# A change to a kernel

A Trainium2 kernel in raw Bass. Each change is traced through the code before it is run; then its result is given, and at the end why.

## The inputs

From the reference program:

~~~python
D_MODEL = 1024
BATCH = 1
SEQ = 256
DEPTH = 2
DEC_BATCH = 1
DEC_SEQ = 256
PAST_LEN = 128
GRID_W = 64
D_FF = 2816
N_EVEN = (DEPTH + 1) // 2
N_ODD = DEPTH // 2
EPS = 1e-6
POOL_WIDTH = D_MODEL // 2
POOL_GROUPS = 4
POOL_GROUP_W = POOL_WIDTH // POOL_GROUPS
POOL_WINDOWS = (2, 4, 8, 16)
HYENA_WIDTH = D_MODEL // 2
HYENA_BANDS = 16
HYENA_EMB = 1 + 2 * HYENA_BANDS
HYENA_FILTER_HIDDEN = 64
HYENA_SHORT = 3
HYENA_MOD_SHIFT = 0.05
HYENA_DECAY_TARGET = 1e-2
HYENA_FAST_DECAY_PCT = 0.3
HYENA_SLOW_DECAY_PCT = 1.5
AB_IN = POOL_WIDTH + 3 * HYENA_WIDTH
AB_OUT = POOL_WIDTH + HYENA_WIDTH
N_HEADS = 16
HEAD_DIM = D_MODEL // N_HEADS
NA_MAX_ROWS = 8
NA_COLS = 16
kernel_name = "hybrid_pool_hyena_natten_encoder"
~~~

The reference program's inputs, by name, type and shape:

~~~text
x_prompt: float32 [1, 256, 1024]
x_sample: float32 [1, 256, 1024]
norm_g: float32 [2, 3, 1024]
ffn_w_gate: float32 [2, 2, 1024, 2816]
ffn_w_up: float32 [2, 2, 1024, 2816]
ffn_w_down: float32 [2, 2, 2816, 1024]
w_in_ab: float32 [1, 1024, 2048]
pool_w: float32 [1, 4, 128, 128]
pool_scale: float32 [1, 512]
short_w: float32 [1, 3, 1536]
short_b: float32 [1, 1536]
filt_w1: float32 [1, 33, 64]
filt_b1: float32 [1, 64]
filt_w2: float32 [1, 64, 64]
filt_b2: float32 [1, 64]
filt_w3: float32 [1, 64, 64]
filt_b3: float32 [1, 64]
filt_freq: float32 [1, 64]
filt_w_out: float32 [1, 64, 1024]
filt_deltas: float32 [1, 1024]
hyena_bias: float32 [1, 512]
w_out_ab: float32 [1, 1024, 1024]
w_qkv: float32 [1, 1024, 3072]
q_norm_g: float32 [1, 64]
k_norm_g: float32 [1, 64]
rpb: float32 [1, 16, 15, 31]
w_o: float32 [1, 1024, 1024]
~~~

## The kernel

This version passes the check below. Parts that the changes do not touch are left out, as marked.

~~~python
from contextlib import ExitStack
import numpy as np
import concourse.bass as bass
from concourse import mybir
F32 = mybir.dt.float32
F32R = mybir.dt.float32r
ACT = mybir.ActivationFunctionType
ALU = mybir.AluOpType
AX = mybir.AxisListType
P = 128
D = 1024
KD = D // P
# ... lines 13 to 16 left out
TOK = NSEQ * SEQ
# ... lines 18 to 29 left out
KH = HW // P
# ... lines 31 to 39 left out
PI_C = float(np.float32(TWO_PI - PI_A - PI_B))
SIN_MAX = 3.1415925
C_ID, C_HEAD, C_EPS, C_T, C_MASK, C_ALL = 0, 128, 130, 131, 133, 197
V_NORM, V_PSCALE, V_SW, V_SB, V_GQ, V_GK, V_B1, V_FREQ, V_ALL = 0, 48, 52, 88, 100, 101, 102, 105, 106
LEAD = 384
# ... lines 45 to 52 stand in the diff
        self.units, self.groups = iters * slots, iters * slots
    def unit(self, i, j):
        return self.unit0 + self.per * i + j
    def group(self, i, j):
        return self.group0 + self.per * i + j
PARTS = ((0, 3), (6, 4), (14, 4))
PARTS_AT_B = 2 * PARTS[0][1] + 1 + KD // 2
SUMS, EVACS_DOWN = 4, 6
RAW_SETS, RAW_BUFS = 3, 7
B_S1, B_A11, B_A12, B_S3, B_A22, B_S2, B_S4 = range(RAW_BUFS)
# ... lines 63 to 68 left out
PRODUCTS = (Product(B_A11, None, H_B11, "X", True, 0), Product(B_S1, 0, H_T1, "Z", True, 0),
# ... lines 70 to 72 left out
class Up:
    kind, nblocks, evacs, kb = "up", 4, 2, KD // 2
    def __init__(self, ffn, part, n):
        first, half = PARTS[part]
        self.ffn, self.part, self.half = ffn, part, half
        self.odd, self.k, self.first, self.last = n % 2, n // 2, part == 0 and n == 0, n == 2 * half - 1
        self.tile = first + n // 2 + half * self.odd
        self.tiles = KF * ffn + first + n
        self.pair = KF // 2 * ffn + first // 2 + n // 2
class Down:
    kind, nblocks, evacs = "down", 7, EVACS_DOWN
    def __init__(self, ffn, part, pair):
        self.ffn, self.part, self.pair = ffn, part, pair
        self.first, self.half = PARTS[part]
# ... lines 87 to 92 left out
        self.bank = ({"Y": 4, "Z": 5, "X": 6, "W": 7} if pair % 2 == 0 else {"Y": 0, "Z": 1, "X": 2, "W": 3})
class Run:
    def __init__(self, name, ffns, shift):
        self.name, self.steps = name, []
        for f in ffns:
            ups = [[Up(f, part, n) for n in range(2 * half)] for part, (_, half) in enumerate(PARTS)]
            self.steps += ups[0]
            for part in range(len(PARTS)):
                self.steps += ups[part + 1][:1] if part + 1 < len(PARTS) else []
                self.steps += [Down(f, part, pair) for pair in range(KD // 2)]
                self.steps += ups[part + 1][1:] if part + 1 < len(PARTS) else []
        self.blocks, self.groups = [], 0
        for t, st in enumerate(self.steps):
            before = self.steps[t - 1] if t else None
# ... lines 107 to 113 stand in the diff
        return self.unit0 + step.block0 + n
    def evac(self, step, n):
        return self.group0 + step.group + n
def plan():
    phases = [Run("run0", (0,), 2), Phase("w_in", KH, 4), Phase("w_out", 2, 4), Run("run1", (1, 2), 1),
              Phase("qkv", PAIRS, 3), Phase("w_o", 2, 4), Run("run2", (3,), 2)]
    unit, group, uses, set_uses, set_downs = 0, 0, [0] * 4, [0] * RAW_SETS, [0] * RAW_SETS
    for n, ph in enumerate(phases):
        ph.unit0, ph.group0, ph.uses0 = unit, group, list(uses)
        unit += ph.units
        group += ph.groups
        if isinstance(ph, Run):
            for st in ph.steps:
                set_uses[st.set] += 1
# ... lines 128 to 133 left out
        ph.before = phases[n - 1] if n else None
        ph.next = phases[n + 1] if n + 1 < len(phases) else None
    return phases
def build_trunk(nc, a, y_prompt, y_sample):
    phases = plan()
# ... lines 139 to 142 left out
    wg, wu, wd = a["ffn_w_gate"], a["ffn_w_up"], a["ffn_w_down"]
    w_in, w_out, w_qkv, w_o = a["w_in_ab"], a["w_out_ab"], a["w_qkv"], a["w_o"]
    bias_dram = nc.dram_tensor("bias_by_column", [GRID_W, HEADS, DR * GRID_W], F32).ap()
    with ExitStack() as ctx:
        def sb(name, shape, dt=F32, where=ctx):
            return where.enter_context(nc.sbuf_tensor(name, shape, dt))
        def sem(name):
            return ctx.enter_context(nc.semaphore(name))
        sb("lead", [P, LEAD // 4])
        x = sb("x", [P, KD, TOK])
        xh = sb("xh", [P, KD, TOK], F32R)
        xl = sb("xl", [P, KD, TOK], F32R)
# ... lines 155 to 160 left out
        rbc = sb("rbc", [P, TOK])
        sqacc = sb("sqacc", [P, TOK])
        sqtmp = sb("sqtmp", [P, 2, TOK])
        ga = [sb(f"ga{s}", [P, TOK]) for s in range(2)]
        ua = [sb(f"ua{s}", [P, TOK]) for s in range(2)]
# ... lines 166 to 170 left out
        seed = small[:, 4 * P + 8:4 * P + 16]
# ... lines 172 to 181 left out
        rest, hsh, hsl, he, ho = region([
            ("rest", [P, RAW_SETS * RAW_BUFS - 8, 4 * P]), ("hsh", [P, KD // 2, 7, SEQ], F32R),
            ("hsl", [P, KD // 2, 7, SEQ], F32R), ("he", [P, 3, SEQ]), ("ho", [P, 5, SEQ])])
        def weights(st, buf, n=1):
            at = RAW_BUFS * st.set + buf
            return area[:, at:at + n, 0:st.kb * P] if at + n <= 8 else rest[:, at - 8:at - 8 + n, 0:st.kb * P]
# ... lines 188 to 221 left out
            ("oh", [P, KD, TOK], F32R), ("ol", [P, KD, TOK], F32R), ("rsum", [P, 2, 2]), ("nmax", [P, 2, 2]),
            ("rq", [P, TT, 2]), ("rk", [P, TOK])])
        wh, wl = wh + [wh2], wl + [wl2]
        pair_bank = {b: ctx.enter_context(nc.psum_tensor(f"bank{b}{b + 1}", [P, 2, TOK], F32)) for b in (0, 4)}
        single = {b: ctx.enter_context(nc.psum_tensor(f"bank{b}", [P, TOK], F32)) for b in (2, 3, 6, 7)}
# ... lines 227 to 234 stand in the diff
        step_in = [[sem(f"step_in{s}{half}") for half in range(2)] for s in range(RAW_SETS)]
        mix_in, toep_in, braw_in = sem("mix_in"), sem("toep_in"), sem("braw_in")
        high, low, unit_done, evac = sem("high"), sem("low"), sem("unit_done"), sem("evac")
        xh_done, xl_done, sq_done, acc_done = sem("xh_done"), sem("xl_done"), sem("sq_done"), sem("acc_done")
        mean_mm, std_done, rbc_done, mean_of_done = sem("mean_mm"), sem("std_done"), sem("rbc_done"), sem("mean_of_done")
        silu_done, gr_done, tsum, hh_done, hl_done = (sem("silu_done"), sem("gr_done"), sem("tsum"), sem("hh_done"),
                                                      sem("hl_done"))
        f_mm, f_step, f_sin = sem("f_mm"), sem("f_step"), sem("f_sin")
        f_clamp, pv_mm = sem("f_clamp"), sem("pv_mm")
        dec_done, filt_mm, filt_done = sem("dec_done"), sem("filt_mm"), sem("filt_done")
        conv_done, tap_done, u_done, ut_mm, ut_done = (sem("conv_done"), sem("tap_done"), sem("u_done"), sem("ut_mm"),
                                                       sem("ut_done"))
        pad_done, win_step, pooled = sem("pad_done"), sem("win_step"), sem("pooled")
        kf_mm, kf_odd, kf_done, u_mm, uo_done = sem("kf_mm"), sem("kf_odd"), sem("kf_done"), sem("u_mm"), sem("uo_done")
        wide_done, prod_done, sum_done, spec_done = (sem("wide_done"), sem("prod_done"), sem("sum_done"),
                                                     sem("spec_done"))
        mix_mm, inv_mm, gated = sem("mix_mm"), sem("inv_mm"), sem("gated")
        pool_ah, pool_al, conv_ah, conv_al = sem("pool_ah"), sem("pool_al"), sem("conv_ah"), sem("conv_al")
        s_mm, s_used, mx_done, exp_done, rs_done, p_done = (sem("s_mm"), sem("s_used"), sem("mx_done"), sem("exp_done"),
                                                            sem("rs_done"), sem("p_done"))
        t_mm, t_done, oh_done, ol_done = sem("t_mm"), sem("t_done"), sem("oh_done"), sem("ol_done")
        sqq_done, sqk_done, heads_done = sem("sqq_done"), sem("sqk_done"), sem("heads_done")
        q_mean, q_std, rq_done, k_mean, k_std, rk_done = (sem("q_mean"), sem("q_std"), sem("rq_done"), sem("k_mean"),
                                                          sem("k_std"), sem("rk_done"))
        kn_done, v_mm, vs_done = sem("kn_done"), sem("v_mm"), sem("vs_done")
        qh_done, ql_done, kh_done, kl_done = sem("qh_done"), sem("ql_done"), sem("kh_done"), sem("kl_done")
        mask_done, gqk_done, y_out = sem("mask_done"), sem("gqk_done"), sem("y_out")
        block = ctx.enter_context(nc.Block())
        def settle(eng):
            eng.wait_ge(low, LOW_CREDIT)
# ... lines 265 to 274 left out
                return w_qkv[bass.ds(j * KD + i, 1)]
            return (w_out if ph.name == "w_out" else w_o)[bass.ds(4 * i + j, 1)]
        @block.sync
        def _(sp):
            def bring_x(n):
# ... lines 280 to 289 stand in the diff
            def bring_half(st, half):
                if st.kind == "up":
                    src = (wu if half else wg)[st.ffn, st.tile]
                else:
                    src = wd[st.ffn, st.d[half], :, st.first * P:(st.first + 2 * st.half) * P]
                sp.dma_start(weights(st, B_A21 if half else B_A11, 2), src.rearrange("p (b c) -> p b c", b=2))\
                  .then_inc(step_in[st.set][half], 16)
            def bring_copies(st):
                size = st.half * P
                sp.dma_start(weights(st, B_S1)[:, 0, :],
                             wd[st.ffn, st.d[1], :, st.first * P:st.first * P + size]).then_inc(copy_in[st.set], 16)
                src = wd[st.ffn, st.d[0], :, st.first * P:st.first * P + 2 * size]
                sp.dma_start(weights(st, B_S2, 2), src.rearrange("p (b c) -> p b c", b=2)).then_inc(copy_in[st.set], 16)
            def run(ph):
# ... lines 304 to 315 stand in the diff
                    elif ph.before:
                        sp.wait_ge(unit_done, ph.before.unit0 + (5 if ph.before.name == "w_o" else 3) + UNIT_CREDIT)
                        if st.set == 0:
                            sp.wait_ge(low, ph.unit0 - 1 + LOW_CREDIT)
                    for half in range(2):
                        bring_half(st, half)
                    if st.kind == "down" and st.by_transfer:
                        bring_copies(st)
            def load(ph, i):
                for j in range(ph.per):
                    if isinstance(i, int) and i == 0 and isinstance(ph.before, Run):
                        sp.wait_ge(low, ph.unit0 - (14 if j < 3 else 7) + LOW_CREDIT)
                    else:
                        sp.wait_ge(low, ph.unit(i, j) - 2 + LOW_CREDIT)
# ... lines 330 to 351 left out
                return ph, i, j + 2
            if last:
                return ph.next, 0, j + 2 - ph.per
            return ph, i + 1, j + 2 - ph.per
        def block_high(act, run, v):
# ... lines 357 to 364 stand in the diff
                which = PRODUCTS[n].sums
                if st.by_transfer:
                    act.wait_ge((sum_s1, sum_s2, sum_s3, sum_s4)[which], 16 * (st.number + 1))
                else:
                    act.wait_ge(sums, SUMS * st.number + (1, 2, 4, 3)[which])
            if v >= 4:
                act.wait_ge(unit_done, run.unit0 + v - 3 + UNIT_CREDIT)
            elif run.before:
                act.wait_ge(unit_done, run.unit0 - 1 + v // 2 + UNIT_CREDIT)
            at = v % 4 * (KD // 2)
            buf = B_A11 + n if st.kind == "up" else PRODUCTS[n].buf
            act.activation(whr[:, at:at + st.kb, :].rearrange("p k c -> p (k c)"), weights(st, buf)[:, 0, :],
                           ACT.Copy).then_inc(high, 1)
        def block_low(dve, run, v):
            st, n = run.blocks[v]
            dve.wait_ge(high, run.unit0 + v + 1)
            at = v % 4 * (KD // 2)
            buf = B_A11 + n if st.kind == "up" else PRODUCTS[n].buf
            dve.tensor_tensor(wlr[:, at:at + st.kb, :].rearrange("p k c -> p (k c)"), weights(st, buf)[:, 0, :],
                              whr[:, at:at + st.kb, :].bitcast(F32).rearrange("p k c -> p (k c)"),
                              ALU.subtract).then_inc(low, 1)
        def split_high(act, ph, i, j):
# ... lines 387 to 394 left out
            act.wait_ge(unit_done, ph.unit(i, j) - back + UNIT_CREDIT)
            act.activation(wh[w][:, 0:ph.kt, :], raw[r][:, 0:ph.kt, :], ACT.Copy).then_inc(high, 1)
        def split_low(dve, ph, i, j):
# ... lines 398 to 403 left out
            dve.tensor_tensor(wl[w][:, 0:ph.kt, :], raw[r][:, 0:ph.kt, :], wh[w][:, 0:ph.kt, :].bitcast(F32),
                              ALU.subtract).then_inc(low, 1)
        phases_of = {st: ph for ph in phases if isinstance(ph, Run) for st in ph.steps}
# ... lines 407 to 413 left out
        def phase_loop(eng, ph, body, after_first=None, first=0):
# ... lines 415 to 424 left out
        def _(act):
            col = lambda n: vec[:, bass.ds(n, 1)]
            act.dma_start(vec[:, :], a["v_params"]).then_inc(vec_in, 16)
            def residual(ph, i, j, norm):
                d = out_chunk(ph, i, j)
                act.wait_ge(evac, ph.group(i, j) + 1 + EVAC_CREDIT)
# ... lines 431 to 436 left out
            def norm_std(norm):
                act.wait_ge(mean_mm, norm + 1)
                act.activation(rbc[:, :], bank[7][:, :], ACT.Sqrt, bias=cst[:, C_EPS:C_EPS + 1]).then_inc(std_done, 1)
# ... lines 440 to 442 left out
            def w_in_run(ph):
                def split(i, j):
                    split_high(act, *ahead(ph, i, j, i == KH - 1))
                def conv(i, j):
                    at, n = CONV_AT[j] + i, CONVS * i + CONV_OF[j]
                    dst = x0[:, i, :] if j == 3 else ua[j][:, :]
                    act.wait_ge(evac, ph.group(i, j) + 1 + EVAC_CREDIT)
# ... lines 450 to 457 left out
                def odd_terms(i):
# ... lines 459 to 461 left out
                    act.activation(uo[:, :, :].rearrange("p a c -> p (a c)"), bank[5][:, :], ACT.Copy).then_inc(uo_done, 1)
                def pool_high(i):
                    g = KH - 1 - i
                    act.wait_ge(mix_mm, i + 1)
                    act.activation(ah[:, g, :], bank[7][:, :], ACT.Copy, scale=col(V_PSCALE + g)).then_inc(pool_ah, 1)
                def conv_high(c):
                    act.wait_ge(gated, c + 1)
                    act.activation(ah[:, KH + c, :], x0[:, c, :], ACT.Copy).then_inc(conv_ah, 1)
# ... lines 470 to 476 left out
                def filter_odd_terms():
                    for n in range(2):
                        act.wait_ge(kf_mm, n + 3)
                        act.activation(ktmp[:, n, :], bank[6 + n][:, :], ACT.Copy).then_inc(kf_odd, 1)
# ... lines 481 to 513 left out
            def ffn_run(ph):
                NB = ph.units
                def residual_of(st, n):
                    d = st.d[n]
                    act.wait_ge(evac, ph.evac(st, 6 if n else 4) + EVAC_CREDIT)
# ... lines 519 to 523 left out
                    act.activation(xh[:, d, :], x[:, d, :], ACT.Copy, scale=col(V_NORM + norm * KD + d)).then_inc(xh_done, 1)
# ... lines 525 to 527 left out
                def even_high(st):
                    act.wait_ge(tsum, 4 * st.pair + 1)
                    act.activation(hsh[:, st.k, H_B11:H_T1 + 1, :], he[:, 0:3:2, :], ACT.Copy).then_inc(hh_done, 1)
                def odd_high(st, sums_of):
                    if sums_of:
                        act.wait_ge(tsum, 4 * st.pair + 4)
                        act.activation(hsh[:, st.k, H_T3:H_T4 + 1, :], ho[:, 2:5, :], ACT.Copy).then_inc(hh_done, 1)
                    else:
                        act.wait_ge(evac, ph.evac(st, 2) + EVAC_CREDIT)
                        act.activation(hsh[:, st.k, H_B21:H_B22 + 1, :], ho[:, 0:2, :], ACT.Copy).then_inc(hh_done, 1)
                for st in ph.steps:
                    prev = st.before
                    late = ph.before is None and st.t == 1
                    for n in range(st.nblocks):
                        v = st.block0 + n
                        if v and v + 3 < NB:
                            block_high(act, ph, v + 3)
                        if v == NB - 2 and ph.next:
                            split_high(act, ph.next, 0, 0)
                        if n == 0 and prev and prev.kind == "down" and prev.ends:
                            residual_of(prev, 1)
                        if st.kind == "up":
                            if n == 0 and prev and prev.kind == "up" and not late:
                                if prev.odd:
                                    odd_high(prev, False)
                                    odd_high(prev, True)
                                else:
                                    even_high(prev)
                            if n == 0 and prev and prev.kind == "down" and not prev.ends:
# ... lines 557 to 567 stand in the diff
                            if n == (3 if st.first else 2) and (ph.before or st.t):
                                gate(st)
                            if n == 3 and st.ffn == 0 and st.part == 0 and st.t == 2:
                                act.dma_start(zT[:, :], a["c_z"]).then_inc(filt_in, 16)
                                act.dma_start(fw1[:, :], a["filt_w1"][0]).then_inc(filt_in, 16)
                                act.dma_start(fw2[:, :], a["filt_w2"][0]).then_inc(filt_in, 16)
                                act.dma_start(fw3[:, :], a["filt_w3"][0]).then_inc(filt_in, 16)
                            if n == 3 and filter_of(st) is not None:
# ... lines 576 to 582 left out
                        else:
                            if n < 2 and prev.kind == "up" and prev.odd:
                                odd_high(prev, n == 1)
                            if n == 5 and st.ends:
                                residual_of(st, 0)
                        if ph.before is None and v in opening:
                            for d in opening[v]:
                                square(d)
                if ph.next:
                    split_high(act, ph.next, 0, 1)
                residual_of(ph.steps[-1], 1)
            def gate(st):
# ... lines 595 to 600 stand in the diff
                act.activation(sqtmp[:, d % 2, :], x[:, d, :], ACT.Square).then_inc(sq_done, 1)
            opening = {1: (2, 3), 2: (4, 5), 3: (6, 7)}
            act.wait_ge(mean_of_done, 1)
            act.activation(seed[:, 7:8], mean_of[:, 0:1], ACT.Square)
            act.wait_ge(vec_in, 16)
            for d in range(KD):
                act.wait_ge(x_in[X_PIECE_OF[d]], 16)
# ... lines 608 to 616 stand in the diff
            square(1)
            def bias_rows(r):
                src = bass.AP(a["rpb"].tensor, (RPB_R // 2 - ROWS + 1 + r) * RPB_C + RPB_C // 2,
                              [[RPB_R * RPB_C, HEADS], [-1, GRID_W], [1, GRID_W]])
                act.dma_start(bias_dram[:, :, r * GRID_W:(r + 1) * GRID_W].rearrange("q h c -> h q c"), src)\
                   .then_inc(toep_in, 16)
            def attention(p, projects, attends, last):
                ph = by["qkv"]
                if projects:
# ... lines 626 to 629 left out
                    for half in range(2):
# ... lines 631 to 636 left out
                    act.wait_ge(evac, ph.group(p, 0) + 1 + EVAC_CREDIT)
# ... lines 638 to 655 left out
                if projects:
                    split_high(act, *ahead(ph, p, 1, last))
                    act.wait_ge(evac, ph.group(p, 1) + 1 + EVAC_CREDIT)
# ... lines 659 to 669 left out
                if projects:
                    act.wait_ge(k_mean, p + 1)
                    act.activation(rk[:, :], bank[3][:, :], ACT.Sqrt, bias=cst[:, C_EPS:C_EPS + 1]).then_inc(k_std, 1)
                    if attends:
                        act.wait_ge(s_mm, 4 * p)
                    act.activation(qh[:, :], qt[:, :], ACT.Copy).then_inc(qh_done, 1)
# ... lines 676 to 682 left out
                if projects:
                    act.wait_ge(kn_done, p + 1)
                    act.activation(kh[:, :], kt[:, :], ACT.Copy).then_inc(kh_done, 1)
# ... lines 686 to 690 left out
                if attends:
                    act.wait_ge(pv_mm, 4 * p + VALUE_CREDIT)
                    settle(act)
                    act.activation(oh[:, bass.ds(p - 1, 1), :], bank[7][:, :], ACT.Copy).then_inc(oh_done, 1)
# ... lines 695 to 714 left out
            for ph in phases:
                if ph.name == "w_in":
                    act.wait_ge(unit_done, ph.unit0 + UNIT_CREDIT)
# ... lines 718 to 740 left out
        def _(dve):
            col = lambda n, rows=P: vec[0:rows, bass.ds(n, 1)]
            dve.memset(sqacc[:, :], 0.0).then_inc(low, LOW_CREDIT)
            dve.memset(mean_of[:, :], 1.0 / D).then_inc(mean_of_done, 1)
            for n, (s, credit) in enumerate(((unit_done, UNIT_CREDIT), (evac, EVAC_CREDIT), (s_used, SCORE_CREDIT),
                                             (t_done, TURN_CREDIT), (pv_mm, VALUE_CREDIT), (ol_done, OUT_CREDIT))):
                dve.memset(seed[:, n:n + 1], 0.0).then_inc(s, credit)
            dve.wait_ge(low, LOW_CREDIT)
            dve.wait_ge(vec_in, 16)
            dve.scalar_tensor_tensor(out=gqk[:, :], in0=vec[:, V_GQ:V_GQ + 1], scalar=HD ** -0.5,
                                     in1=vec[:, V_GK:V_GK + 1], op0=ALU.mult, op1=ALU.mult).then_inc(gqk_done, 1)
            def filter_layer(n):
                s = 6 * n
                dve.wait_ge(f_mm, n + 1)
                dve.tensor_scalar(fa[:, :], bank[6][0:HID, 0:SEQ], col(V_B1 + n, HID), col(V_FREQ, HID),
                                  ALU.add, ALU.mult).then_inc(f_step, 1)
                dve.wait_ge(f_step, s + 1)
                dve.tensor_scalar(fk[:, :], fa[:, :], 1.0 / TWO_PI, MAGIC, ALU.mult, ALU.add).then_inc(f_step, 1)
                dve.wait_ge(f_step, s + 2)
                dve.tensor_scalar(fk[:, :], fk[:, :], MAGIC, None, ALU.subtract).then_inc(f_step, 1)
# ... lines 761 to 770 left out
            def part_low(norm, d):
                dve.wait_ge(xh_done, chunk_base(norm) + d + 1)
                dve.scalar_tensor_tensor(out=xl[:, bass.ds(d, 1), :], in0=x[:, bass.ds(d, 1), :],
                                         scalar=col(V_NORM + norm * KD + d), in1=xh[:, bass.ds(d, 1), :].bitcast(F32),
                                         op0=ALU.mult, op1=ALU.subtract).then_inc(xl_done, 1)
# ... lines 776 to 783 left out
            def norm_factor(norm):
                dve.wait_ge(std_done, norm + 1)
                dve.reciprocal(rbc[:, :], rbc[:, :]).then_inc(rbc_done, 1)
# ... lines 787 to 790 left out
            def scaled(ph, i, j, out, b, shape=None):
                dve.wait_ge(unit_done, ph.unit(i, j) + 1 + UNIT_CREDIT)
# ... lines 793 to 795 left out
                dve.tensor_tensor(out, src, r, ALU.mult).then_inc(evac, 1)
            def evacuate(ph, i, j):
                if ph.name in NEXT_NORM:
                    d = out_chunk(ph, i, j)
                    b = unit_bank(ph, i, j)
                    dve.wait_ge(unit_done, ph.unit(i, j) + 1 + UNIT_CREDIT)
                    out = x[:, bass.ds(d, 1), :]
                    dve.scalar_tensor_tensor(out=out, in0=bank[b][:, :], scalar=1.0, in1=x[:, bass.ds(d, 1), :],
                                             op0=ALU.mult, op1=ALU.add).then_inc(evac, 1)
                    residual_low(NEXT_NORM[ph.name], d, j % 2)
            def w_in_run(ph):
# ... lines 807 to 813 left out
                def taps(i, j):
# ... lines 815 to 818 left out
                    dve.scalar_tensor_tensor(out=dst[:, :, 1:SEQ], in0=src[:, :, 0:SEQ - 1], scalar=col(V_SW + at),
                                             in1=dst[:, :, 1:SEQ], op0=ALU.mult, op1=ALU.add).then_inc(tap_done, 1)
                    dve.wait_ge(tap_done, 2 * n + 1)
                    dve.scalar_tensor_tensor(out=dst[:, :, 0:SEQ - 1], in0=src[:, :, 1:SEQ],
                                             scalar=col(V_SW + 6 * KH + at), in1=dst[:, :, 0:SEQ - 1],
                                             op0=ALU.mult, op1=ALU.add).then_inc(tap_done, 1)
                def product(i):
# ... lines 826 to 829 left out
                    for q in range(2):
                        dve.tensor_tensor(up[:, q, :, :], v[:, q, :, :], x1[:, q, :, :], ALU.mult).then_inc(u_done, 1)
# ... lines 832 to 862 left out
                def products(i):
# ... lines 864 to 867 left out
                    for n, out in enumerate((t1, t2)):
                        dve.tensor_tensor(out[:, :, :, :], wide[:, :, :, :],
                                          kfb[:, :, n, i * P:(i + 1) * P].unsqueeze(2).to_broadcast([P, 2, 2 * NSEQ, P]),
                                          ALU.mult).then_inc(prod_done, 1)
# ... lines 872 to 882 left out
                def gate_with(c):
# ... lines 884 to 887 left out
                    dve.tensor_tensor(view, inverse, view, ALU.mult).then_inc(gated, 1)
# ... lines 889 to 965 left out
            def ffn_run(ph):
                NB = ph.units
                def done(st, n):
                    dve.wait_ge(unit_done, ph.unit(st, n) + 1 + UNIT_CREDIT)
                def gate(st):
                    done(st, 1)
                    dve.tensor_tensor(ga[st.tiles % 2][:, :], bank[st.bank][:, :], rbc[:, :], ALU.mult).then_inc(evac, 1)
                def factor(st):
# ... lines 974 to 979 stand in the diff
                    dst = (ho if st.odd else he)[:, 0:2, :].rearrange("p s t -> p (s t)")
                    dve.tensor_tensor(dst, bank[st.bank + 1][:, :], ga[st.tiles % 2][:, :], ALU.mult).then_inc(evac, 1)
                def even_sum(st):
                    dve.wait_ge(evac, ph.evac(st, 2) + EVAC_CREDIT)
                    dve.tensor_tensor(he[:, 2, :], he[:, 0, :], he[:, 1, :], ALU.subtract).then_inc(tsum, 1)
                def odd_sums(st):
                    dve.wait_ge(evac, ph.evac(st, 2) + EVAC_CREDIT)
                    dve.tensor_tensor(ho[:, 2, :], ho[:, 1, :], he[:, 1, :], ALU.subtract).then_inc(tsum, 1)
                    dve.wait_ge(tsum, 4 * st.pair + 2)
                    dve.scalar_tensor_tensor(out=ho[:, 3, :], in0=ho[:, 2, :], scalar=-1.0, in1=he[:, 0, :],
                                             op0=ALU.mult, op1=ALU.subtract).then_inc(tsum, 1)
                    dve.wait_ge(tsum, 4 * st.pair + 3)
                    dve.tensor_tensor(ho[:, 4, :], ho[:, 3, :], ho[:, 0, :], ALU.add).then_inc(tsum, 1)
                def even_low(st):
                    dve.wait_ge(hh_done, 3 * st.pair + 1)
                    dve.tensor_tensor(hsl[:, st.k, H_B11:H_T1 + 1, :], he[:, 0:3:2, :],
                                      hsh[:, st.k, H_B11:H_T1 + 1, :].bitcast(F32), ALU.subtract).then_inc(hl_done, 1)
                def odd_low(st, sums_of):
                    dve.wait_ge(hh_done, 3 * st.pair + (3 if sums_of else 2))
                    at = slice(H_T3, H_T4 + 1) if sums_of else slice(H_B21, H_B22 + 1)
                    dve.tensor_tensor(hsl[:, st.k, at, :], ho[:, 2:5, :] if sums_of else ho[:, 0:2, :],
                                      hsh[:, st.k, at, :].bitcast(F32), ALU.subtract).then_inc(hl_done, 1)
                def add(st, n, out, src, sign, earlier=None):
                    done(st, n)
                    if earlier:
                        dve.wait_ge(evac, ph.evac(st, earlier) + EVAC_CREDIT)
                    dve.scalar_tensor_tensor(out=out, in0=src, scalar=0.5 * sign, in1=out, op0=ALU.mult, op1=ALU.add)\
                       .then_inc(evac, 1)
# ... lines 1008 to 1024 left out
                for st in ph.steps:
                    prev = st.before
                    late = ph.before is None and st.t == 1
# ... lines 1028 to 1032 left out
                    for n in range(st.nblocks):
# ... lines 1034 to 1038 left out
                        if n < 2 and prev and prev.kind == "down" and prev.ends and FFN_NEXT[prev.ffn] is not None:
                            if n == 0:
                                part_low(FFN_NEXT[prev.ffn], prev.d[1])
                            else:
                                add_squares(FFN_NEXT[prev.ffn], prev.d[1], 1)
                        if st.kind == "up":
                            if n == 0 and prev and prev.kind == "up" and not late:
                                if prev.odd:
                                    odd_low(prev, False)
                                    odd_low(prev, True)
                                else:
                                    even_low(prev)
                            if n == 0 and prev and prev.kind == "down" and not prev.ends:
                                even_low(ph.steps[prev.t - KD // 2])
                            if st.first and n == 2 and ph.before:
                                norm_factor(FFN_NORM[st.ffn])
                                gate(st)
                                sums_cleared(FFN_NORM[st.ffn])
# ... lines 1057 to 1067 stand in the diff
                                if late:
                                    even_low(ph.steps[0])
                                    gate(st)
                                factor(st)
                                if filter_of(st) is not None:
                                    filter_layer(filter_of(st))
                            if n == 3 and (ph.before or st.t):
                                hidden(st)
                        else:
                            if n < 2 and prev.kind == "up" and prev.odd:
                                if n == 0:
                                    odd_low(prev, False)
# ... lines 1080 to 1085 left out
                            if n == 5 and st.ends and FFN_NEXT[st.ffn] is not None:
                                part_low(FFN_NEXT[st.ffn], st.d[0])
                            if n == 6 and st.ends and FFN_NEXT[st.ffn] is not None:
                                add_squares(FFN_NEXT[st.ffn], st.d[0], 0)
                        if ph.before is None and v in opening:
                            for d in opening[v]:
                                add_squares(0, d, d % 2)
                if ph.next:
                    last = ph.steps[-1]
                    part_low(FFN_NEXT[last.ffn], last.d[1])
                    split_low(dve, ph.next, 0, 1)
                    add_squares(FFN_NEXT[last.ffn], last.d[1], 1)
            opening = {1: (2, 3), 2: (4, 5), 3: (6, 7)}
            for d in range(KD):
# ... lines 1100 to 1108 stand in the diff
            def attention(p, projects, attends, last):
                ph = by["qkv"]
                def maxima(h):
                    s, a_ = h // 2, h % 2
                    n = 4 * (p - 1) + h
                    dve.wait_ge(s_mm, n + 1)
                    for t in range(2):
                        dve.scalar_tensor_tensor(out=sc[:, h, t, :], in0=bank[4 + h % 2][:, t * SEQ:(t + 1) * SEQ],
                                                 scalar=rq[:, 2 * s + t, a_:a_ + 1],
                                                 in1=bmask[:, a_, (2 - 2 * t) * GRID_W:(6 - 2 * t) * GRID_W],
                                                 op0=ALU.mult, op1=ALU.add).then_inc(s_used, 1)
# ... lines 1120 to 1122 left out
                def normalise(h):
# ... lines 1124 to 1127 left out
                    for t in range(2):
                        dve.tensor_scalar(sc[:, h, t, :], sc[:, h, t, :], rsum[:, h % 2, t:t + 1], None,
                                          ALU.mult).then_inc(p_done, 1)
# ... lines 1131 to 1162 left out
                if projects:
# ... lines 1164 to 1172 left out
                    dve.scalar_tensor_tensor(out=kt[:, :], in0=kt[:, :], scalar=gqk[:, 0:1], in1=rk[:, :],
                                             op0=ALU.mult, op1=ALU.mult).then_inc(kn_done, 1)
                    split_low(dve, *ahead(ph, p, 2, last))
                if attends:
                    dve.wait_ge(oh_done, p)
                    dve.tensor_tensor(ol[:, bass.ds(p - 1, 1), :], bank[7][:, :],
                                      oh[:, bass.ds(p - 1, 1), :].bitcast(F32), ALU.subtract).then_inc(ol_done, 1)
# ... lines 1180 to 1218 left out
        def _(pe):
# ... lines 1220 to 1236 left out
            def unit(ph, i, j, waits=None, hooks={}, ks=None, order=None):
                w = split_place(ph, i, j)[0]
                hi, lo = (ah, al) if ph.name == "w_out" else (oh, ol) if ph.name == "w_o" else (xh, xl)
                b = unit_bank(ph, i, j)
                order = order or range(ph.kt)
                ks = ks or order
                if ks[0] == order[0]:
                    pe.wait_ge(low, ph.unit(i, j) + 1 + LOW_CREDIT)
                if ks[0] == order[0] and (ph.name == "qkv" or isinstance(i, int) and i == 0 and j == 0):
                    pe.wait_ge(*bank_read(ph, i, j))
                after = None
                if ph.name != "qkv":
                    after = bank_read(ph, i + (j + 1) // ph.per, (j + 1) % ph.per)
                for k in ks:
                    if k in hooks:
                        hooks[k]()
                    if waits and waits[k]:
                        pe.wait_ge(*waits[k])
                    last = three(bank[b][:, :], w, k, b, hi, lo, k, start=k == order[0], stop=k == order[-1],
                                 between=after if k == order[-1] else None)
                if ks[-1] == order[-1]:
                    last.then_inc(unit_done, 1)
            def ffn_run(ph):
                def group(out, v, kk, hi, lo, start, stop, onto=False):
                    at = v % 4 * (KD // 2) + kk
                    pe.matmul(out, whr[:, at, :], hi, start=start, stop=False, skip_group_check=onto)
                    pe.matmul(out, whr[:, at, :], lo, start=False, stop=False, skip_group_check=onto)
                    return pe.matmul(out, wlr[:, at, :], hi, start=False, stop=stop, skip_group_check=onto)
                def up_block(st, n):
                    norm = FFN_NORM[st.ffn]
                    b = st.bank + n // 2
                    for kk in range(KD // 2):
                        k = n % 2 * (KD // 2) + kk
                        if st.first and n < 2:
# ... lines 1271 to 1283 stand in the diff
                        pe.wait_ge(evac, ph.evac(st, pr.reads) + EVAC_CREDIT)
                    pairs = 3 * (st.hpair + st.half)
                    for k in range(st.half):
                        if st.pair == 0 and n in (0, 2, 3) and k in (0, st.half - 1):
                            of_all, of_last = {0: (-2, -2), 2: (-3, -1), 3: (-3, 0)}[n]
                            pe.wait_ge(hl_done, pairs + (of_last if k else of_all))
                        out = bank[st.bank[pr.into]][:, 0:SEQ]
                        last = group(out, st.block0 + n, k, hsh[:, k, pr.place, :], hsl[:, k, pr.place, :],
                                     start=pr.fresh and k == 0, stop=k == st.half - 1, onto=not pr.fresh)
                    last.then_inc(unit_done, 1)
                for st in ph.steps:
                    prev = st.before
                    if prev:
                        seen = 4 if st.kind == "up" and prev.kind == "down" else 0
# ... lines 1298 to 1303 stand in the diff
                        pe.wait_ge(low, ph.unit(st, n) + 1 + LOW_CREDIT)
                        if st.kind == "up":
                            up_block(st, n)
                        else:
                            down_block(st, n)
# ... lines 1309 to 1323 left out
            def w_in_run(ph):
                def filters():
                    pe.wait_ge(mix_in, 16 * 7)
                    for n in range(4):
                        t, half = n // 2, n % 2
# ... lines 1329 to 1378 left out
                unit(ph, 0, 0, waits=[(xl_done, chunk_base(norm) + k + 1) for k in range(KD)])
# ... lines 1380 to 1400 left out
            def attention(p, projects, attends, last_one):
# ... lines 1402 to 1445 left out
                def turn_values():
                    pe.wait_ge(evac, by["qkv"].group(p - 1, 2) + 1 + EVAC_CREDIT)
# ... lines 1448 to 1471 left out
                if not projects:
# ... lines 1473 to 1475 left out
                    pe.wait_ge(evac, ph.group0 - 1 + EVAC_CREDIT)
# ... lines 1477 to 1484 left out
                if not attends:
                    unit(ph, 0, 0, waits=[(xl_done, chunk_base(4) + k + 1) for k in range(KD)])
# ... lines 1487 to 1517 left out
        def _(pool):
            def onto(st, dst, src, landed):
                pool.dma_start(weights(st, dst)[:, 0, :], weights(st, src)[:, 0, :], accum_op=ALU.add).then_inc(landed, 16)
            of = lambda st, buf: weights(st, buf)[:, 0, :]
            def first_sums(st):
                for half in range(2):
                    pool.wait_ge(step_in[st.set][half], 16 * st.loads)
                if not st.by_transfer:
                    pool.tensor_tensor(of(st, B_S1), of(st, B_A21), of(st, B_A22), ALU.add).then_inc(sums, 1)
                    pool.wait_ge(sums, SUMS * st.number + 1)
                    pool.tensor_tensor(of(st, B_S2), of(st, B_S1), of(st, B_A11), ALU.add).then_inc(sums, 1)
# ... lines 1529 to 1633 left out
def tiles(w):
# ... lines 1635 to 1658 left out
~~~

## The check

Each version is built for the chip and then run in the instruction-level simulator with its race detector on. The run must end, and the outputs must be finite and agree with the reference within bounds. A version can fail by a data race, a semaphore race, a deadlock, NaN or inf, wrong values, a read of memory that it has not written, or a refusal by the build. The simulator fills memory that was never written with NaN and refuses most reads of bytes that still belong to an earlier tile. The race detector takes semaphore waits and drains, with what follows from them, as order. Queue order serves between TensorE's matmuls and transposes, except in the row-tile case below; on another engine it does not order a compute instruction's write after an earlier compute instruction's read, whatever the distance. It also counts as data races, when nothing orders them, two engines on one PSUM bank and 32-partition quadrant, reads included; two matmuls from different row tiles of one tiling mode into one bank and quadrant; and two Pool instructions in which different Q7 cores both read or both write the same 16 partitions, the cores being counted from each operand's start partition. A wait on an engine's compute instruction covers its earlier compute instructions. Most reads of SBUF or PSUM bytes last written under another tensor's name are refused, padding included.

## Change 1, to the kernel above

~~~diff
--- before.py
+++ after.py
@@ -45,8 +45,9 @@
 WARM_UP = 9
 UNIT_CREDIT, EVAC_CREDIT, LOW_CREDIT = 2, 2, 3
 SCORE_CREDIT, TURN_CREDIT, VALUE_CREDIT, OUT_CREDIT = 4, 2, 2, 1
-X_PIECES = ((0, 1), (1, 2), (2, 4), (4, 6), (6, 8))
-X_PIECE_OF = (0, 1, 2, 2, 3, 3, 4, 4)
+X_PIECES = ((0, 1), (1, 2), (2, 3), (3, 4), (4, 6), (6, 8))
+X_PIECE_OF = (0, 1, 2, 3, 4, 4, 5, 5)
+OPENING_BLOCKS = (0, 2, 1, 3)
 class Phase:
     def __init__(self, name, iters, slots):
         self.name, self.iters, self.per, self.kt = name, iters, slots, KD
@@ -107,7 +108,7 @@
             st.t, st.before, st.set, st.block0, st.group = t, before, (t + shift) % RAW_SETS, len(self.blocks), self.groups
             if st.kind == "up":
                 st.bank = 2 - before.bank if before and before.kind == "up" else 0
-            self.blocks += [(st, n) for n in range(st.nblocks)]
+            self.blocks += [(st, n) for n in (OPENING_BLOCKS if name == "run0" and t == 0 else range(st.nblocks))]
             self.groups += st.evacs
         self.units = len(self.blocks)
     def unit(self, step, n):
@@ -227,8 +228,9 @@
         bank = [single[b] if b in single else pair_bank[b // 4 * 4][:, b % 4, :] for b in range(8)]
         raw_in = [sem(f"raw_in{s}") for s in range(4)]
         const_in, vec_in, filt_in, out_in = sem("const_in"), sem("vec_in"), sem("filt_in"), sem("out_in")
-        x_in = [sem(f"x_in{s}") for s in range(5)]
-        first_in = sem("first_in")
+        x_in = [sem(f"x_in{s}") for s in range(len(X_PIECES))]
+        first_in = [sem(f"first_in{s}") for s in range(2)]
+        first_gate, first_hidden = sem("first_gate"), sem("first_hidden")
         sums = sem("sums")
         sum_s1, sum_s2, sum_s3, sum_s4 = sem("sum_s1"), sem("sum_s2"), sem("sum_s3"), sem("sum_s4")
         copy_in = [sem(f"copy_in{s}") for s in range(RAW_SETS)]
@@ -280,10 +282,11 @@
                 at = slice(*X_PIECES[n])
                 sp.dma_start(x[:, at, :].rearrange("p k t -> p (k t)"),
                              a["x_tokens"][:, at.start * TOK:at.stop * TOK]).then_inc(x_in[n], 16)
-            def bring_first_weights(st, half):
+            def bring_first_weights(st, which, half):
                 size = KD // 2 * P
-                sp.dma_start(weights(st, B_A11 + half)[:, 0, :], wg[0, 0, :, half * size:(half + 1) * size])\
-                  .then_inc(step_in[st.set][0] if half else first_in, 16)
+                sp.dma_start(weights(st, B_A11 + 2 * which + half)[:, 0, :],
+                             (wu if which else wg)[0, 0, :, half * size:(half + 1) * size])\
+                  .then_inc(step_in[st.set][which] if half else first_in[which], 16)
             def bring_weights(ph, i, j):
                 sp.dma_start(raw[j].rearrange("p k c -> p (k c)"),
                              unit_source(ph, i, j).rearrange("o p c -> (o p) c")).then_inc(raw_in[j], 16)
@@ -304,12 +307,14 @@
                 for st in ph.steps:
                     if ph.before is None and st.t == 0:
                         bring_x(0)
-                        bring_first_weights(st, 0)
-                        bring_x(1)
-                        bring_first_weights(st, 1)
-                        for n in range(2, 5):
+                        bring_first_weights(st, 0, 0)
+                        bring_first_weights(st, 1, 0)
+                        for n in range(1, 4):
                             bring_x(n)
-                        bring_half(st, 1)
+                        bring_first_weights(st, 0, 1)
+                        for n in range(4, 6):
+                            bring_x(n)
+                        bring_first_weights(st, 1, 1)
                         continue
                     if st.t >= RAW_SETS:
                         sp.wait_ge(low, ph.unit(ph.steps[st.t - RAW_SETS + 1], 0) + LOW_CREDIT)
@@ -357,8 +362,8 @@
             st, n = run.blocks[v]
             if st.kind == "up" or PRODUCTS[n].sums is None:
                 half = n // 2 if st.kind == "up" else int(PRODUCTS[n].buf == B_A22)
-                if run.before is None and v == 0:
-                    act.wait_ge(first_in, 16)
+                if run.before is None and v < 2:
+                    act.wait_ge(first_in[v], 16)
                 else:
                     act.wait_ge(step_in[st.set][half], 16 * st.loads)
             else:
@@ -557,11 +562,16 @@
                                 act.wait_ge(unit_done, ph.unit(st, 0) + UNIT_CREDIT)
                                 even_high(ph.steps[prev.t - KD // 2])
                             if late and n == 0:
+                                first_taken(prev, 1)
+                            if late and n == 1:
+                                first_taken(prev, 3)
                                 act.wait_ge(const_in, 16)
+                                act.activation(seed[:, 7:8], seed[:, 7:8], ACT.Sqrt)
                                 norm_std(0)
-                            if late and n == 1:
-                                gate(prev)
                             if late and n == 2:
+                                act.wait_ge(first_gate, 1)
+                                act.activation(ga[0][:, :], ga[0][:, :], ACT.Silu).then_inc(silu_done, 1)
+                            if late and n == 3:
                                 even_high(prev)
                             if st.first and ph.before and n == 2:
                                 norm_std(FFN_NORM[st.ffn])
@@ -595,6 +605,9 @@
                 g = ga[st.tiles % 2]
                 act.wait_ge(evac, phases_of[st].evac(st, 1) + EVAC_CREDIT)
                 act.activation(g[:, :], g[:, :], ACT.Silu).then_inc(silu_done, 1)
+            def first_taken(st, n):
+                act.wait_ge(unit_done, phases_of[st].unit(st, 3 if n == 3 else 2) + 1 + UNIT_CREDIT)
+                act.activation((ua if n == 3 else ga)[0][:, :], bank[st.bank + n // 2][:, :], ACT.Copy).then_inc(evac, 1)
             def square(d):
                 if d >= 2:
                     act.wait_ge(acc_done, d - 1)
@@ -608,9 +621,9 @@
                 act.activation(xh[:, d, :], x[:, d, :], ACT.Copy, scale=col(V_NORM + d)).then_inc(xh_done, 1)
                 if d == 0:
                     block_high(act, phases[0], 0)
+                    block_high(act, phases[0], 1)
                 if d == 3:
-                    block_high(act, phases[0], 1)
-            block_high(act, phases[0], 2)
+                    block_high(act, phases[0], 2)
             act.dma_start(cst[:, :], a["c_small"]).then_inc(const_in, 16)
             block_high(act, phases[0], 3)
             square(0)
@@ -974,6 +987,16 @@
                     g = ga[st.tiles % 2]
                     dve.wait_ge(silu_done, st.tiles + 1)
                     dve.tensor_tensor(g[:, :], g[:, :], rbc[:, :], ALU.mult).then_inc(gr_done, 1)
+                def first_scaled(st):
+                    dve.wait_ge(evac, ph.evac(st, 1) + EVAC_CREDIT)
+                    dve.tensor_tensor(ga[0][:, :], ga[0][:, :], rbc[:, :], ALU.mult).then_inc(first_gate, 1)
+                def first_product(st):
+                    dve.wait_ge(evac, ph.evac(st, 2) + EVAC_CREDIT)
+                    dve.wait_ge(gr_done, st.tiles + 1)
+                    dve.tensor_tensor(he[:, 0:2, :].rearrange("p s t -> p (s t)"), ua[0][:, :], ga[0][:, :], ALU.mult)\
+                       .then_inc(first_hidden, 1)
+                    dve.wait_ge(first_hidden, 1)
+                    dve.tensor_tensor(he[:, 2, :], he[:, 0, :], he[:, 1, :], ALU.subtract).then_inc(tsum, 1)
                 def hidden(st):
                     done(st, 3)
                     dve.wait_ge(gr_done, st.tiles + 1)
@@ -1057,11 +1080,10 @@
                             elif not st.first and n == 1:
                                 if late:
                                     norm_factor(0)
-                                    gate(ph.steps[0])
+                                    first_scaled(ph.steps[0])
                                     sums_cleared(0)
                                     factor(ph.steps[0])
-                                    hidden(ph.steps[0])
-                                    even_sum(ph.steps[0])
+                                    first_product(ph.steps[0])
                                 else:
                                     gate(st)
                             if n == (3 if st.first else 2) and (ph.before or st.t):
@@ -1100,9 +1122,9 @@
                 part_low(0, d)
                 if d == 0:
                     block_low(dve, phases[0], 0)
+                    block_low(dve, phases[0], 1)
                 if d == 3:
-                    block_low(dve, phases[0], 1)
-            block_low(dve, phases[0], 2)
+                    block_low(dve, phases[0], 2)
             block_low(dve, phases[0], 3)
             add_squares(0, 0, 0)
             add_squares(0, 1, 1)
@@ -1271,13 +1293,31 @@
                             pe.wait_ge(xl_done, chunk_base(norm) + k + 1)
                         if st.first and ph.before and n == 2 and kk == 1:
                             norm_mean(norm)
-                        if ph.before is None and st.t == 1 and n == 0 and kk == 3:
+                        if ph.before is None and st.t == 1 and n == 1 and kk == 3:
                             norm_mean(0)
                         if filter_of(st) is not None and n == 1 and kk == 2:
                             filter_layer(filter_of(st))
                         last = group(bank[b][:, :], st.block0 + n, kk, xh[:, k, :], xl[:, k, :],
                                      start=k == 0, stop=k == KD - 1)
                     last.then_inc(unit_done, 1)
+                def opening_blocks(st):
+                    pe.wait_ge(low, ph.unit(st, 0) + 1 + LOW_CREDIT)
+                    for k in range(KD // 2):
+                        pe.wait_ge(xl_done, k + 1)
+                        for v in range(2):
+                            if k == 0 and v == 1:
+                                pe.wait_ge(low, ph.unit(st, 1) + 1 + LOW_CREDIT)
+                            last = group(bank[st.bank + v][:, :], v, k, xh[:, k, :], xl[:, k, :], start=k == 0, stop=False)
+                            if k == KD // 2 - 1:
+                                last.then_inc(unit_done, 1)
+                    for v in range(2):
+                        pe.wait_ge(low, ph.unit(st, 2 + v) + 1 + LOW_CREDIT)
+                        for kk in range(KD // 2):
+                            k = KD // 2 + kk
+                            pe.wait_ge(xl_done, k + 1)
+                            last = group(bank[st.bank + v][:, :], 2 + v, kk, xh[:, k, :], xl[:, k, :], start=False,
+                                         stop=kk == KD // 2 - 1)
+                        last.then_inc(unit_done, 1)
                 def down_block(st, n):
                     pr = PRODUCTS[n]
                     if pr.reads:
@@ -1298,6 +1338,9 @@
                         pe.wait_ge(evac, ph.evac(prev, seen) + EVAC_CREDIT)
                     elif ph.before:
                         pe.wait_ge(evac, ph.group0 - 3 + EVAC_CREDIT)
+                    if ph.before is None and st.t == 0:
+                        opening_blocks(st)
+                        continue
                     for n in range(st.nblocks):
                         if ph.before and st.t == 0 and n == 2 or ph.before and st.t == 1 and n in (0, 2):
                             pe.wait_ge(evac, ph.group0 - 2 + EVAC_CREDIT if st.t == 0 else ph.group0 + EVAC_CREDIT)
~~~

### Trace

1. The hunks in order.
   - `X_PIECES` goes from 5 to 6 pieces, `X_PIECE_OF` follows, and `OPENING_BLOCKS = (0, 2, 1, 3)` is new.
   - `Run.blocks` uses that order for run0 step 0.
   - Semaphores: `x_in` is sized by pieces, `first_in` becomes two, and `first_gate` and `first_hidden` are new.
   - SP: `bring_first_weights` takes `which`, and the opening DMAs are reordered.
   - ACT `block_high`: v < 2 waits on `first_in[v]`.
   - ACT late step (t == 1): `first_taken` at n = 0 and 1, `norm_std(0)` moves to n = 1, Silu on `ga[0]` at n = 2, and `even_high(prev)` moves from n = 2 to n = 3.
   - ACT helper `first_taken` copies banks 0 and 1 into `ga[0]` and `ua[0]` and increments `evac`.
   - ACT and DVE opening: blocks 0 and 1 are split after d = 0, and block 2 after d = 3.
   - DVE: `first_scaled` and `first_product` replace `gate`, `hidden` and `even_sum` for step 0.
   - PE: `norm_mean(0)` moves to n = 1, and `opening_blocks` interleaves banks 0 and 1.

2. Weights and buffers. Do the new DMAs fill what the splits read? `B_A11 + 2 * which + half` gives buffers 1, 2 (gate) and 3, 4 (up). The split reads `B_A11 + n`, so positions v = 0..3 with n = 0, 2, 1, 3 read buffers 1, 3, 2, 4. Position 0 waits `first_in[0]` (which 0, half 0) and position 1 waits `first_in[1]` (which 1, half 0). Position 2 has half = 0 and waits `step_in[2][0]`, raised by (0, 1). Position 3 waits `step_in[2][1]`, raised by (1, 1). Each `step_in` still gains 16 from step 0. Every byte is landed under its own semaphore.

3. X pieces. d = 0..7 waits on pieces 0, 1, 2, 3, 4, 4, 5, 5, whose ranges cover those chunks, and SP issues all six. This closes.

4. PE opening. Do positions and banks agree? `group(bank[st.bank + v], v, ...)` puts position 0 (gate, first half) into bank 0 and position 1 (up, first half) into bank 1. The second loop uses blocks 2 and 3 with k = 4..7 into banks 0 and 1. `start` is set once per bank, at k = 0, and `stop` at the last matmul. The Trainium skill's PSUM page says that `first_mm` clears only the output's own bank, so interleaving two banks leaves both partial sums alone. The order of `unit_done` is positions 0, 1, 2, 3. The reuse wait `unit_done >= unit0 + v - 3` for v = 4 therefore means that position 0 is finished. Waits on `low` of 1, 2, 3, 4 above credit match the `block_low` order.

5. Copies of the first sums. `first_taken(prev, 1)` waits for `unit(st, 2) + 1 = 3` units, at which bank 0 is complete; PE is then in bank 1, a different bank. `first_taken(prev, 3)` waits for 4. Both increment `evac`, from credit 2 to 3 and then 4. DVE `first_scaled` waits for `evac(st,1)` = 1 + 2 = 3, and `first_product` for 4, so the copies are ordered before their readers. Step 2, back in banks 0 and 1, waits for `evac(st1, 0)` = 2 + 2 = 4. This closes.

6. The norm at n = 1. ACT `norm_std(0)` needs `mean_mm`, which PE raises in block 5 at kk = 3. Block 5 needs `low` for positions up to 5 and no new evacuation. `norm_factor(0)` on DVE then passes. `first_scaled` multiplies `ga[0]` and raises `first_gate`. Its read of the fresh `rbc` rests on the left-out end of `norm_factor`. DVE then enters `factor(ph.steps[0])`, which waits for `silu_done >= 1`.

7. ACT at step 1, n = 2. It issues `block_high` of position 9 (needs 6 units done, which PE reaches). Then `act.wait_ge(first_gate, 1)` is met and Silu raises `silu_done` to 1. DVE finishes `factor`, then `first_product`, which writes `he[:, 0:2, :]` and `he[:, 2, :]` and raises `tsum` to 1. DVE then leaves n = 1.

8. What does ACT issue next, still in n = 2? The line `if late and n == 3: even_high(prev)` is skipped. The following unchanged lines are `if n == (3 if st.first else 2) and (ph.before or st.t): gate(st)`. Step 1 is `Up(0, 0, 1)`, so `first` is false, and st.t = 1 is true; `gate(st)` therefore runs now. It does `act.wait_ge(evac, phases_of[st].evac(st, 1) + EVAC_CREDIT)`. Step 1's group base is 2, so the value is 2 + 1 + 2 = 5. `evac` stands at 4 after step 5.

9. Who raises `evac` to 5? The next increment is DVE's `gate(st)` for step 1, which multiplies bank 2 by `rbc`. For the late step it is not at n = 1, where the `late` branch took the steps of 6 and 7. It stands at n = 2 as `if late: even_low(ph.steps[0])` followed by `gate(st)`. So DVE must pass `even_low(ph.steps[0])` first.

10. What does `even_low` wait for? `dve.wait_ge(hh_done, 3 * st.pair + 1)` with pair 0 is `hh_done >= 1`. Its increments are in ACT's `even_high` and `odd_high` alone. No such call comes earlier on ACT: step 0 has no `prev`, and at step 1, n = 0, the `even_high` branch carries `and not late`. The only supply is `even_high(prev)` at n = 3, behind the `gate(st)` of step 8.

11. Could another `evac` increment open it? PE raises none. ACT's own two are spent. On DVE, `gate(st)` and later `hidden(st)` both lie behind `even_low`. In the earlier code `even_high(prev)` was issued at n = 2 ahead of ACT's `gate(st)`, so `hh_done` came first. With it at n = 3 the cycle closes: ACT waits for `evac` 5 from DVE, and DVE waits for `hh_done` 1 from ACT. It does not depend on timing.

12. Remaining places. `seed[:, 7:8]` is written by the early Square and reread in place by Sqrt after `unit_done` waits that depend on later ACT work, so it is ordered. The Silu in place follows `first_gate`, and `ua[0]` follows `evac` 4. All new ACT and DVE operands are accesses to SBUF, or PSUM reads, which the engines allow.

13. Weighing. The data paths of the opening, its banks and its counters hold up. The circular wait between ACT `gate(st)` and DVE `even_low(ph.steps[0])` in run0 step 1, n = 2, is certain on every schedule and comes early in the run. The forecast is that both engines stop there for ever and the rest of the kernel starves.

Verdict before the run: it deadlocks (chance of passing: 3 in 100).

### Result

The version deadlocked.

~~~text
DeadlockException: Deadlock detected!
simulate(): machine quiescent with 45 timeline(s) still parked — deadlock:
  core 0 I-18613: parked on SemWait { wait: SyncWait { sync_type: semaphore, id: 126, ant_name: Some("step_in00"), wait_mode: sem_ge_imm, wait_value: Some(48), wait_reg: None }, receive_overhead_ns: 8 }
  core 0 I-3919: parked on SemWait { wait: SyncWait { sync_type: semaphore, id: 150, ant_name: Some("hh_done"), wait_mode: sem_ge_imm, wait_value: Some(1), wait_reg: None }, receive_overhead_ns: 7 }
  core 0 I-73: parked on SemWait { wait: SyncWait { sync_type: semaphore, id: 136, ant_name: Some("low"), wait_mode: sem_ge_imm, wait_value: Some(15), wait_reg: None }, receive_overhead_ns: 0 }
  core 0 I-742: parked on SemWait { wait: SyncWait { sync_type: semaphore, id: 138, ant_name: Some("evac"), wait_mode: sem_ge_imm, wait_value: Some(5), wait_reg: None }, receive_overhead_ns: 8 }
  core 0 I-8183: parked on SemWait { wait: SyncWait { sync_type: semaphore, id: 136, ant_name: Some("low"), wait_mode: sem_ge_imm, wait_value: Some(14), wait_reg: None }, receive_overhead_ns: 29 }
[cut]
~~~

## Trying a fix

Steps 8 to 11 found it: the parked waits on `evac` 5 and `hh_done` 1 are ACT's `gate(st)` and DVE's `even_low`. A repair has to raise `hh_done` before ACT's `gate(st)`; calling `even_high(prev)` right after the Silu supplies it.

~~~diff
--- before.py
+++ after.py
@@ -572,5 +572,4 @@
                                 act.wait_ge(first_gate, 1)
                                 act.activation(ga[0][:, :], ga[0][:, :], ACT.Silu).then_inc(silu_done, 1)
-                            if late and n == 3:
                                 even_high(prev)
                             if st.first and ph.before and n == 2:
~~~

The Silu lets DVE pass `factor` and `first_product`, which raises `tsum` to 1. `even_high(prev)` then raises `hh_done` to 1, DVE raises `evac` to 5, and ACT's `gate(st)` passes. No count changes, and `even_low` still orders the first reads of `he` and `ga[0]` before their reuse. The remaining risk is a race or wrong value that the deadlock hid, likely only around left-out waits. Chance of passing: 88 in 100.

The patched version passed the check.

The run confirms that the opening passes once `even_high(prev)` comes before ACT's `gate(st)`; the patched version was not run on a chip. The patch cures the cycle and keeps the rest of the change. It gives up the later place of `even_high(prev)`, behind `block_high` of position 10. The try says that a repair has to raise `hh_done` before ACT's `gate(st)`; that is too strict. Moving DVE's `even_low(ph.steps[0])` behind its own `gate(st)` would break the cycle too, since `evac` would reach 5 first, but no run tested it.

## Why change 1 failed

The deciding rule comes from the code: each engine reaches its waits in program order, so a wait cannot be met by a signal that its own engine issues later, directly or through another engine. Before the change, `even_high(prev)` stood at n = 2 ahead of ACT's `gate(st)`, which protected these lines. A chip would hang too, because the Trainium skill on debugging hangs lists unsatisfiable semaphore waits as a cause.

The trace in hindsight. The forecast was right, and by the real cause; steps 8 to 11 decided it, and they hold. Step 6 rested on the left-out end of `norm_factor` for the order of `rbc`; the patched version keeps `first_scaled` and passed the check, which supports that doubt closing in the simulator only.

To carry over. When a change moves a signalling call to a later place in one engine's program, check the waits now ahead of it on that engine, and whether whatever is to meet them first waits for the moved signal, directly or through other engines.
